# A change to a kernel

A Trainium2 kernel in raw Bass. Each change is traced through the code before it is run; then its result is given, and at the end why.

## The inputs

From the reference program:

~~~python
D_MODEL = 1024
BATCH = 1
SEQ = 512
DEPTH = 1
CHUNK = 64
N_PREV_CHUNKS = 8
BAND_CHUNKS = N_PREV_CHUNKS + 1
N_HEADS = 16
HEAD_DIM = 64
D_ATTN = N_HEADS * HEAD_DIM
D_CONV = D_MODEL
CONV_WIDTH = 3
MAX_REL = 256
D_FF = 4 * D_MODEL
N_BRANCHES = 2
EPS = 1e-6
NEG_INF = -1e30
Q_BLOCK = 128
SB_WIDTH = D_MODEL // 2
SB_HEAD_DIM = 64
SB_HEADS = SB_WIDTH // SB_HEAD_DIM
ML_WIDTH = D_MODEL - SB_WIDTH
ML_HEADS = 4
ML_HEAD_DIM = ML_WIDTH // ML_HEADS
MIX_WIDTH = SB_WIDTH + ML_WIDTH
CONV_WIDTH_2 = 4
IN_SIZES = (SB_WIDTH, SB_WIDTH, SB_WIDTH, 2 * ML_WIDTH, ML_WIDTH, ML_WIDTH, ML_HEADS, ML_HEADS)
IN_WIDTH = 3 * SB_WIDTH + 4 * ML_WIDTH + 2 * ML_HEADS
PEER_HEADS = 8
PEER_NKEYS = 128
PEER_EXPERTS = PEER_NKEYS * PEER_NKEYS
PEER_TOPK = 16
PEER_QDIM = 256
PEER_HALF = PEER_QDIM // 2
PEER_TOKEN_BLOCK = 128
N_MOD = 6
_drawn_inputs = setup_inputs
def setup_inputs(seed=0):
    out = dict(first_inputs(seed))
    for name, value in second_inputs(seed + 1).items():
        if name != "x":
            out[name + "_2"] = value
    return out
def setup_inputs(seed=0):
    import zlib
    import numpy as np
    out = dict(_drawn_inputs(seed))
    spreads = {}
    factors = {'q_norm_g': 7.044,
     'k_norm_g': 8.0,
     'conv_b': 3.798,
     'b_gate': 7.142,
     'g_norm1_2': 7.891,
     'b_igate_2': 64.0,
     'b_fgate_2': 3.47,
     'g_q_sb_2': 8.0,
     'g_k_sb_2': 8.0,
     'g_out_sb_2': 45.507,
     'g_out_ml_2': 29.055,
     'g_norm2_2': 12.988}
    for name, (base, spread) in spreads.items():
        noise = np.random.default_rng([zlib.crc32(name.encode()), seed]).standard_normal(out[name].shape)
        drawn = base * np.exp(spread * noise) if base else spread * noise
        out[name] = __import__('jax').numpy.asarray(drawn.astype(out[name].dtype))
    for name, factor in factors.items():
        out[name] = (out[name] * factor).astype(out[name].dtype)
    return out
~~~

## The kernel

This version passes the check below. Parts that the changes do not touch are left out, as marked.

~~~python
from contextlib import ExitStack
import concourse.bass as bass
from concourse import mybir
F32 = mybir.dt.float32
U32 = mybir.dt.uint32
ACT = mybir.ActivationFunctionType
ALU = mybir.AluOpType
AX = mybir.AxisListType
S, D, P = 512, 1024, 128
T, HALVES, TT = 256, 2, 2
KT = D // P
EPS = 1e-6
# ... lines 13 to 15 left out
NH2, HD2 = 8, 64
NML, HDML = 4, 128
SBW = NH2 * HD2
# ... lines 19 to 23 left out
VROW = NML * (HDML + 1)
E = 2 * (VROW - NML * HDML) / T
# ... lines 26 to 102 left out
ENTRIES = []
for _g, (_s0, _s1) in enumerate(GROUPS):
    ENTRIES += range(_s0, _s1)
# ... lines 106 to 112 stand in the diff
for _p, _e in enumerate(ENTRIES):
    _r = _p % NUV0 if _p < CHANGE else (_p - CHANGE + NUV0) % NUV1
    _fills[_r] += 1
# ... lines 116 to 135 left out
def build(nc, a, out):
    ctx = ExitStack()
    with ctx:
        def sb(name, shape, dt=F32):
            return ctx.enter_context(nc.sbuf_tensor(name, shape, dt))
        def sem(name):
            return ctx.enter_context(nc.semaphore(name))
        reg = sb("reg", [P, NUNIT * T])
        ring = sb("ring", [P, NRING, KT, BW])
        uv0 = sb("uv0", [P, NUV0, 2 * D])
# ... lines 146 to 153 left out
        after = sb("after", [P, 2 * P])
        iota16 = sb("iota16", [P, 16])
        singles = sb("singles", [P, 3])
        epsc, unused, q_gain = singles[:, 0:1], singles[:, 1:2], singles[:, 2:3]
        scr = sb("scr", [P, 4, T])
        rstd = sb("rstd", [P, T])
        spare = sb("spare", [P, 4, T])
        toep = sb("toep", [P, 2, 512])
        hroot = sb("hroot", [P, T])
# ... lines 163 to 169 left out
        mod = sb("mod", [P, 48])
# ... lines 171 to 176 left out
        mean_ml = ml_cols[:, 2, :].rearrange("p (e t) -> p e t", t=TT)
        mean_sb = sb("mean_sb", [P, 2 * TT * 4])
# ... lines 179 to 195 left out
        PS = ctx.enter_context(nc.psum_tensor("PS", [P, 8, 512], F32))
# ... lines 197 to 208 left out
        H = units(8, 8)
# ... lines 210 to 226 left out
        half_square = [rstd, hroot]
# ... lines 228 to 242 left out
        UV = [uv0[:, r, :] for r in range(NUV0)] + [ringf[:, r * 2 * D:(r + 1) * 2 * D] for r in range(NRING)]
# ... lines 244 to 263 left out
        def col(name, k=0):
            return par[:, COLS[name] + k:COLS[name] + k + 1]
        w_loaded = [sem(f"w_loaded{r}") for r in range(NRING)]
# ... lines 267 to 274 stand in the diff
        toep_loaded = [sem("toep_loaded0"), sem("toep_loaded1")]
        corner = sem("corner")
        rel_loaded, rel_turned, rel_stored, q_turned = (sem(n) for n in (
            "rel_loaded", "rel_turned", "rel_stored", "q_turned"))
        s_mm, s_max, s_exp, s_rinv, s_norm, p_xpose, p_copy, pv_mm, y_done = (sem(n) for n in (
            "s_mm", "s_max", "s_exp", "s_rinv", "s_norm", "p_xpose", "p_copy", "pv_mm", "y_done"))
        merge_a, merged_done, relu_sq = sem("merge_a"), sem("merged_done"), sem("relu_sq")
        silu_done, ada_acc, ada_mm, mod_done, gain_done = (sem(n) for n in (
            "silu_done", "ada_acc", "ada_mm", "mod_done", "gain_done"))
        conv2, tanh_qk, silu_qk, om_tanh, om_done, kv_stored, kv_loaded = (sem(n) for n in (
            "conv2", "tanh_qk", "silu_qk", "om_tanh", "om_done", "kv_stored", "kv_loaded"))
        gate_mm, gate_act, gate_row, b_xpose, b_copy, ones_col = (sem(n) for n in (
            "gate_mm", "gate_act", "gate_row", "b_xpose", "b_copy", "ones_col"))
        neg_done, z_mm, z_in, sb_ln, sb_sp, r_mm, sb_arg, sb_exp, y_mm, y2_copy = (sem(n) for n in (
            "neg_done", "z_mm", "z_in", "sb_ln", "sb_sp", "r_mm", "sb_arg", "sb_exp", "y_mm", "y2_copy"))
        ml_qk, ml_bc, ml_arg, ml_exp, ml_p, ml_mm, ml_abs, ml_max, ml_rec, ml_y, ml_sq = (sem(n) for n in (
            "ml_qk", "ml_bc", "ml_arg", "ml_exp", "ml_p", "ml_mm", "ml_abs", "ml_max", "ml_rec", "ml_y", "ml_sq"))
        y2_sq, y2_sum, mix_root, mix_rec, mix_norm, mix_xpose, mix_sb, mix_ml = (sem(n) for n in (
            "y2_sq", "y2_sum", "mix_root", "mix_rec", "mix_norm", "mix_xpose", "mix_sb", "mix_ml"))
        sub_loaded, sc_mm, sc_done, top_done, tok_xpose, tok_copy, x_stored = (sem(n) for n in (
            "sub_loaded", "sc_mm", "sc_done", "top_done", "tok_xpose", "tok_copy", "x_stored"))
        cand_done, best_done, gate_arg, gate_exp, gate_inv, gated, picked, routed = (sem(n) for n in (
            "cand_done", "best_done", "gate_arg", "gate_exp", "gate_inv", "gated", "picked", "routed"))
        dot_done, gelu_done, coef_done, diag_done, moe_mm, acc_done, fin_a, fin_b, stored = (sem(n) for n in (
            "dot_done", "gelu_done", "coef_done", "diag_done", "moe_mm", "acc_done", "fin_a", "fin_b", "stored"))
        stored_last = sem("stored_last")
        uv_in = [sem(f"uv_in{r}") for r in range(NUV1)]
# ... lines 302 to 307 left out
        def rms_bank(a_):
            return 6 if a_ == 4 else 4
# ... lines 310 to 399 left out
        def _(gp):
            gp.memset(ones_d[:, :], 1.0 / D).then_inc(consts, 1)
            gp.memset(epsc[:, :], EPS).then_inc(consts, 1)
# ... lines 403 to 458 left out
        def _(pe):
# ... lines 460 to 477 left out
            def weights_block(n, moving, token_major=False, first=True, last=True, fresh=None, single=False, steps=True,
                              ready=None):
                pe.wait_ge(w_loaded[n % NRING], 16 * (n // NRING + 1))
                for t in range(2):
                    if first and LANE_NO[n][t]:
                        pe.wait_ge(evac[LANE[n][t]], LANE_NO[n][t])
                    for k in range(KT):
                        if fresh is not None and t == 0:
                            pe.wait_ge(h_done, fresh + k + 1)
# ... lines 487 to 510 left out
            def h(k):
                return H[:, k, :]
            def rms(a_):
                for k in range(KT):
                    pe.wait_ge(rms_sq, KT * a_ + k + 1)
                    pe.matmul(PS[:, 4, 0:T], ones_d[:, :], scr[:, k % 4, :], start=k == 0, stop=k == KT - 1)\
                        .then_inc(rms_mm, 1)
            def rms_sum(a_, k):
                pe.wait_ge(rms_sq, KT * a_ + k + 1)
                pe.matmul(PS[:, rms_bank(a_), 0:T], ones_d[:, :], scr[:, k % 4, :], start=k == 0, stop=k == KT - 1)\
                    .then_inc(rms_mm, 1)
            def residual_blocks(kind, a_, moving, ready=None):
                j = 0
                for i in range(4):
                    for _ in weights_block(NO[1, kind, i], moving, ready=ready if i == 0 else None):
                        if j >= 3:
                            rms_sum(a_, j - 3)
                        j += 1
                for k in (5, 6, 7):
                    rms_sum(a_, k)
            def head_means(hf, which, j):
                at = NQK * hf + 8 * which + 2 * j
                if j == 0 and which:
                    pe.wait_ge(rt_done, 3 * hf + which)
                pe.wait_ge(sq_done, at + 2)
                for odd in range(2):
                    pe.matmul(PS[64 * odd:64 * odd + 64, 5, 0:T], half_sel[:, 6 - 2 * j:70 - 2 * j],
                              scr[:, 2 * (j % 2) + odd, :], start=j == 0, stop=j == 3, **LAX).then_inc(ms_done, 1)
# ... lines 539 to 545 stand in the diff
                    pe.matmul(PS[:, spread_bank(odd), 0:T], spread[o:o + 64, 2 * j:2 * j + 2, :].rearrange("p a b -> p (a b)"),
                              hroot[o:o + 64, :], start=True, stop=True, **LAX).then_inc(hb_done, 1)
            def attention(hf):
                k_, v = K[hf], V[hf]
# ... lines 550 to 616 left out
            def mixers(hf):
                _, _, ab = sb_bufs(hf)
                base, mb, nkt, R0 = NH2 * hf, NML * hf, 2 * hf + 2, 1024
                def logits(c):
                    o = HD2 * (c % 2)
# ... lines 622 to 625 left out
                    for kt in range(nkt):
                        at, qs = causal(hf, kt)
                        k_ = KS0[o:o + HD2, c // 2, kt * P:(kt + 1) * P] if hf and kt < 2 else \
                            KS[o:o + HD2, c // 2, (kt - 2 * hf) * P:(kt - 2 * hf + 1) * P]
                        mm = pe.matmul(PSF[:, at], k_, QS[o:o + HD2, c // 2, qs], start=kt % 2 == 0, stop=True, **LAX)
                    mm.then_inc(z_mm, 1)
                def sums(c):
                    a_ = ab[c % 3]
# ... lines 634 to 636 left out
                    for kt in range(nkt):
                        at, qs = causal(hf, kt)
                        mm = pe.matmul(PSF[:, R0 + at.start:R0 + at.stop], tri[:, :], a_[:, at],
                                       start=kt % 2 == 0, stop=True, **LAX)
                        for k2 in range(kt + 1, nkt):
                            at2, qs2 = causal(hf, k2)
                            mm = pe.matmul(PSF[:, R0 + at.start + qs2.start - qs.start:R0 + at.stop], ones_1[:, 0:P],
                                           a_[:, at2], start=False, stop=True, **LAX)
                    mm.then_inc(r_mm, 1)
                def values(c):
# ... lines 647 to 653 left out
                    for tt in range(TT):
                        c0 = P * tt + HD2 * (c % 2)
                        for kt in range(2 * hf + tt + 1):
                            vv = VS0[:, kt, :] if hf and kt < 2 else VS[:, kt - 2 * hf, :]
                            mm = pe.matmul(PS[:, 4, c0:c0 + HD2], ab[c % 3][:, causal_block(hf, kt, tt)],
                                           vv[:, c * HD2:(c + 1) * HD2], start=kt == 0, stop=kt == 2 * hf + tt, **LAX)
# ... lines 660 to 678 left out
                def ml_values(e):
# ... lines 680 to 686 left out
                    for tt in range(TT):
                        for kt in range(2 * hf + tt + 1):
                            vv = VL0[:, kt, :] if hf and kt < 2 else VL[:, kt - 2 * hf, :]
                            mm = pe.matmul(PS[:, 5, T * tt:T * tt + HDML + 1], wts[:, causal_block(hf, kt, tt)],
                                           vv[:, e * (HDML + 1):(e + 1) * (HDML + 1)],
# ... lines 692 to 747 left out
            def half(hf):
# ... lines 749 to 754 left out
                for which, kind in ((0, K1), (1, V1)):
                    for i in range(4):
                        for t in weights_block(NO[hf, kind, i], h, token_major=kind == V1):
                            j = 2 * i + t
                            if j == 0:
                                head_means(hf, which, 3)
                            elif kind == K1 and t == 0:
                                head_means(hf, 1, i - 1)
                            if 3 <= j < 7:
                                head_spreads(hf, which, j - 3)
# ... lines 765 to 814 left out
                for k in range(KT):
                    for g in range(2):
                        mm = pe.matmul(PS[32 * g:32 * g + NML, 7, 0:T], w_if[:, k, g * NML:(g + 1) * NML], H[:, k, :],
# ... lines 818 to 873 left out
                for g in range(8):
                    src, tt, part = H if g < 4 else X[hf], g % 4 // 2, g % 2
# ... lines 876 to 881 left out
                if hf == 0:
                    for g in range(2):
                        pe.wait_ge(tok_copy, 7 + g)
                        for j in range(4):
                            k = 40 + 4 * g + j
                            mm = pe.matmul(PS[:, 4 + g, j * P:(j + 1) * P], mod[:, k:k + 1].broadcast_to([P, P]),
# ... lines 888 to 896 left out
        def _(act):
            def expert_steps():
                for g in range(NG + 1):
                    if g:
                        act.wait_ge(coef_done, g)
                        for s in range(*GROUPS[g - 1]):
                            if on_pe(s):
# ... lines 904 to 906 left out
                                act.activation(diag[:, n % 4, :], ident[:, :], ACT.Copy, scale=coef[:, s % 16:s % 16 + 1])\
# ... lines 908 to 918 left out
            def gate_exps(item):
                act.wait_ge(gate_arg, item + 1)
                act.activation(soft_e[:, :], soft_e[:, :], ACT.Exp, accum_out=soft_sum[:, 0:1]).then_inc(gate_exp, 1)
# ... lines 922 to 935 left out
            def ready_for(func):
                act.activation(unused[:, :], epsc[:, :], func)
            def ready_for_soft():
                act.preload_act_table_set("natural_log_exp_and_others")
            def rms_square(a_, src, k):
                if k >= 4:
                    act.wait_ge(rms_mm, KT * a_ + k - 3)
# ... lines 943 to 956 stand in the diff
                            rms_square(a_, X[1], 2 * (i // per) + t)
# ... lines 958 to 973 stand in the diff
                    for t in range(2):
                        m = m0 + 2 * i + t
                        tile_wait(act, n, t)
# ... lines 977 to 984 left out
                    tick(hf, kind, i)
            def head_root(hf, which):
                at = NQK * hf + 8 * which
# ... lines 988 to 994 stand in the diff
                    for t in range(2):
                        j = 2 * i + t
                        tile_wait(act, n, t)
# ... lines 998 to 1008 left out
            def attention(hf):
                base = 2 * NH1 * hf
                def exps(i):
# ... lines 1012 to 1015 left out
                    act.activation(PROB[:, i % 4, 0:w], PROB[:, i % 4, 0:w], ACT.Exp, bias=negmax[:, i % 4:i % 4 + 1],
                                   scale=-1.0, accum_out=rowsum[:, i % 4:i % 4 + 1]).then_inc(s_exp, 1)
                def normalise(i):
                    w = (2 * hf + i % TT + 1) * P
                    act.wait_ge(s_rinv, base + i + 1)
                    act.activation(PROB[:, i % 4, 0:w], PROB[:, i % 4, 0:w], ACT.Copy, scale=rinv[:, i % 4:i % 4 + 1])\
# ... lines 1022 to 1031 left out
                def fill_tile(j):
                    kind, i, t = FILL1[j // 8], j % 8 // 2, j % 2
                    n = NO[hf, kind, i]
                    if kind != CP:
                        tile_wait(act, n, t)
                        dst, b = (GCM, 8) if kind == GC else (GA_[hf], 0)
                        act.activation(dst[:, j % 8, :], out_tile(n, t), ACT.Tanh, bias=half_b[:, b + j % 8:b + j % 8 + 1],
                                       scale=0.5).then_inc(evac_sem(n, t), 1)
# ... lines 1040 to 1060 left out
            def half(hf):
                act.wait_ge(rms_mm, KT * (4 * hf + 1))
# ... lines 1063 to 1069 left out
                ready_for(ACT.Exp)
# ... lines 1071 to 1091 left out
                            settle()
                    tick(hf, UP, i)
                if hf:
                    residual_squares(DN, 6)
# ... lines 1096 to 1101 stand in the diff
                        .then_inc(tanh_qk, 1)
                head_squares(hf, Q2, NQK * hf + 16, QS)
                head_squares(hf, K2, NQK * hf + 20, KS)
# ... lines 1105 to 1107 left out
                ready_for_soft()
                act.activation(row_a, row_a, ACT.Exp, scale=-1.0).then_inc(gate_act, 1)
                act.wait_ge(gate_act, 3 * hf + 2)
                act.activation(row_a, row_a, ACT.Ln, bias=ones_1[0:NML, 0:1]).then_inc(gate_act, 1)
# ... lines 1112 to 1127 left out
                ready_for_soft()
                def soft(c):
                    a_ = ab[c % 3]
# ... lines 1131 to 1133 left out
                    act.activation(a_, zb[c % 2], ACT.Abs).then_inc(sb_ln, 1)
                    act.wait_ge(sb_ln, 3 * (base + c) + 1)
                    act.activation(a_, a_, ACT.Exp, scale=-1.0).then_inc(sb_ln, 1)
                    act.wait_ge(sb_ln, 3 * (base + c) + 2)
                    act.activation(a_, a_, ACT.Ln, bias=ones_1[:, 0:1]).then_inc(sb_ln, 1)
# ... lines 1139 to 1143 left out
                def ml_exps(e):
                    act.wait_ge(ml_arg, 8 * hf + nkt * (e + 1))
                    act.activation(wts[:, 0:ncausal(hf)], wts[:, 0:ncausal(hf)], ACT.Exp).then_inc(ml_exp, 1)
# ... lines 1147 to 1152 left out
                def ml_abs_of(e):
                    act.wait_ge(ml_mm, mb + e + 1)
                    act.activation(den[:, e, :], PS[:, 5, :].rearrange("p (t x) -> p t x", x=T)[:, :, HDML], ACT.Abs)\
                        .then_inc(ml_abs, 1)
                def ml_scale(e):
                    act.wait_ge(ml_rec, mb + e + 1)
                    for tt in range(TT):
                        act.activation(mixed_tok(hf, 4 + e, tt), PS[:, 5, T * tt:T * tt + HDML], ACT.Copy,
                                       scale=den[:, e, tt:tt + 1]).then_inc(ml_y, 1)
                    for tt in range(TT):
# ... lines 1163 to 1165 left out
                        act.activation((scr, spare)[tt][:, 3, P:T], mixed_tok(hf, 4 + e, tt), ACT.Square,
                                       accum_out=mean_ml[:, e, tt:tt + 1]).then_inc(ml_sq, 1)
# ... lines 1168 to 1170 left out
                ready_for_soft()
# ... lines 1172 to 1176 left out
                ready_for_soft()
# ... lines 1178 to 1182 left out
                act.activation(em_cols[:, :, :], PS[:, 5, TT * NML:2 * TT * NML].rearrange("p (t h) -> p t h", h=NML), ACT.Exp,
                               scale=-1.0).then_inc(b_copy, 1)
                for c in range(NH2):
                    act.wait_ge(sb_arg, base + c + 1)
                    act.activation(ab[c % 3], zb[c % 2], ACT.Exp).then_inc(sb_exp, 1)
# ... lines 1188 to 1199 left out
                    if kind == VM:
                        dst = VL[:, t, :].rearrange("p (e x) -> p e x", x=HDML + 1)[:, 2 * i:2 * i + 2, 0:HDML]
                        act.activation(dst, out_tile(n, t).rearrange("p (e x) -> p e x", x=HDML), ACT.Copy)\
# ... lines 1203 to 1210 left out
                    if c >= 6:
                        for j in ((0, 1, 2), (3,))[c - 6]:
                            evac_wait(act, NO[hf, OM, j // 2], j % 2)
# ... lines 1214 to 1227 stand in the diff
                if hf:
                    residual_squares(WO2, 7)
# ... lines 1230 to 1235 stand in the diff
                                   PS[:, 4 + m % 2, 0:T].rearrange("p (t n) -> p t n", n=NK),
                                   ACT.Copy).then_inc(sc_done, 1)
                if hf == 0:
                    act.wait_ge(kv_stored, 16)
                for m in range(16):
# ... lines 1241 to 1253 left out
                    else:
                        settle()
                    if (hf, m) == (0, 7):
# ... lines 1257 to 1263 stand in the diff
                    if g < 8:
                        dst = (H2 if g < 4 else XSTAGE)[hf][:, g % 4 // 2, 512 * (g % 2):512 * (g % 2) + 512]
                    else:
# ... lines 1267 to 1280 left out
        def _(dve):
# ... lines 1282 to 1294 left out
            def routing(item):
# ... lines 1296 to 1302 left out
                dve.tensor_tensor(cand.rearrange("p (i j) -> p i j", j=TOPK), side_v[0].unsqueeze(2).broadcast_to(square),
                                  side_v[1].unsqueeze(1).broadcast_to(square), ALU.add).then_inc(cand_done, 1)
# ... lines 1305 to 1327 left out
                dve.tensor_reduce(picks[:, :, :].rearrange("p s k -> p (s k)"), oh, AX.X, ALU.add).then_inc(picked, 1)
                dve.wait_ge(picked, 5 * item + 5)
                dve.scalar_tensor_tensor(experts[:, 16 * it:16 * it + 16], picks[:, 0, :], float(NK), picks[:, 1, :],
                                         ALU.mult, ALU.add).then_inc(routed, 1)
            def gate_weights(item):
                it = item % 16
                dve.wait_ge(gate_exp, item + 1)
                dve.reciprocal(soft_sum[:, 1:2], soft_sum[:, 0:1]).then_inc(gate_inv, 1)
# ... lines 1336 to 1338 left out
            def dot_products(g):
# ... lines 1340 to 1342 left out
                for s in range(s0, s1):
                    u = UV[BUF[s]][:, 0:D]
                    dve.wait_ge(uv_in[BUF[s]], 16 * TIMES[s])
                    dve.tensor_tensor_reduce(out=u, in0=u, in1=H2[s // 256][:, s // NSLOT % 2, :], scale=1.0, scalar=0.0,
                                             op0=ALU.mult, op1=ALU.add, accum_out=dots[:, s % 16:s % 16 + 1])\
# ... lines 1348 to 1358 left out
            def accumulate(g):
                dve.wait_ge(coef_done, g + 1)
                for s in range(*GROUPS[g]):
                    if not on_pe(s):
# ... lines 1363 to 1370 left out
                        else:
                            dve.wait_ge(acc_done, n)
                            dve.scalar_tensor_tensor(acc[:, :], v, c, acc[:, :], ALU.mult, ALU.add).then_inc(acc_done, 1)
            def finish(t):
# ... lines 1375 to 1379 left out
                if shared:
                    dve.tensor_tensor(acc[:, :], PS[:, 6:8, :].rearrange("p b n -> p (b n)"), acc[:, :], ALU.add)\
# ... lines 1382 to 1386 left out
                dve.tensor_tensor(x, x, acc[:, :], ALU.add).then_inc(fin_b, 1)
            def merge_last():
                dve.wait_ge(moe_mm, PE_NO[NS])
                dve.wait_ge(acc_done, NS - 2 - PE_NO[NS - 2])
                dve.tensor_tensor(acc[:, :], PS[:, 6:8, :].rearrange("p b n -> p (b n)"), acc[:, :], ALU.add).then_inc(fin_a, 1)
            def finish_last():
# ... lines 1393 to 1395 left out
                for half_row in range(2):
# ... lines 1397 to 1399 left out
                    dve.tensor_tensor(x[:, cols], x[:, cols], acc[:, cols], ALU.add).then_inc(fin_b, 1)
# ... lines 1401 to 1428 left out
                for _ in range(TICKS[n]):
                    next(experts_dve)
            def only_ticks(hf, *kinds):
# ... lines 1432 to 1457 stand in the diff
                                         ALU.mult, ALU.mult).then_inc(hn_done, 1)
            def attention(hf):
                base = 2 * NH1 * hf
                def biased(i):
# ... lines 1462 to 1467 left out
                    dve.tensor_tensor_reduce(out=PROB[:, i % 4, 0:w], in0=PS[:, i % 3, 0:w],
                                             in1=toep[:, hd % 2, w - 1::-1], scale=1.0, scalar=-NEG,
                                             op0=ALU.add, op1=ALU.min, accum_out=negmax[:, i % 4:i % 4 + 1])\
                        .then_inc(s_max, 1)
                def inverse(i):
# ... lines 1473 to 1475 left out
                    dve.reciprocal(rinv[:, i % 4:i % 4 + 1], rowsum[:, i % 4:i % 4 + 1]).then_inc(s_rinv, 1)
# ... lines 1477 to 1479 left out
                def fill_tile(j):
                    kind, i, t = FILL1[j // 8], j % 8 // 2, j % 2
                    n = NO[hf, kind, i]
                    if kind == CP:
                        tile_wait(dve, n, t)
                        evac_wait(dve, NO[hf, GC, i], t)
                        dve.scalar_tensor_tensor(GCM[:, j % 8, :], GCM[:, j % 8, :], 1.0, out_tile(n, t),
                                                 ALU.add, ALU.mult).then_inc(evac_sem(n, t), 1)
# ... lines 1488 to 1505 left out
            def half(hf):
# ... lines 1507 to 1510 left out
                def modulation(kind):
                    for _, i in zip(range(N_ADA[kind]), ada):
# ... lines 1513 to 1515 left out
                        for k in range(1, KT):
                            dve.wait_ge(ada_acc, KT * i + k)
                            dve.scalar_tensor_tensor(ac, ring[:, n % NRING, k, :], silu_c[:, k:k + 1], ac, ALU.mult, ALU.add)\
                                .then_inc(ada_acc, 1)
                def mod_part(g):
                    c0, c1 = ((0, 2 * ADA_EARLY), (2 * ADA_EARLY, 48))[g]
                    dve.wait_ge(ada_mm, c1)
                    dve.tensor_tensor(mod[:, c0:c1], PS[:, 5, c0:c1], par[:, COLS["b_ada"] + c0:COLS["b_ada"] + c1], ALU.add)\
# ... lines 1524 to 1526 left out
                    dve.scalar_tensor_tensor(gs[:, g, :], mod[:, 24 * g + 8:24 * g + 16], 1.0, par[:, gain:gain + 8],
                                             ALU.add, ALU.mult).then_inc(gain_done, 1)
# ... lines 1529 to 1534 left out
                if hf == 0:
                    dve.wait_ge(rel_loaded, 16)
                    dve.tensor_scalar(REL, REL, -1.0, None, ALU.mult).then_inc(rel_turned, 1)
                    dve.tensor_scalar(q_gain[:, :], col("q_g"), -HD1 ** -0.5, None, ALU.mult).then_inc(q_turned, 1)
# ... lines 1539 to 1546 stand in the diff
                                head_scale(hf, which, j - 3, 1, tiles[:, 2 * j - 5, :], gain)
                        tick(hf, kind, i)
                        modulation(kind)
                if hf == 0:
# ... lines 1551 to 1572 left out
                for i in range(4):
                    n = NO[hf, BG, i]
                    for t in range(2):
# ... lines 1576 to 1580 left out
                        dve.tensor_scalar(c, UC[:, j, 2:T + 2], col("conv_w", 16 + j), col("conv_b", j), ALU.mult, ALU.add)\
                            .then_inc(conv_a, 1)
                        dve.wait_ge(conv_a, 2 * at + 1)
                        dve.scalar_tensor_tensor(c, UC[:, j, 1:T + 1], col("conv_w", 8 + j), c, ALU.mult, ALU.add)\
                            .then_inc(conv_a, 1)
                        dve.wait_ge(conv_a, 2 * at + 2)
                        dve.scalar_tensor_tensor(c, UC[:, j, 0:T], col("conv_w", j), c, ALU.mult, ALU.add).then_inc(conv_b, 1)
# ... lines 1588 to 1592 left out
                for i in range(4):
                    n = NO[hf, AP_, i]
                    for t in range(2):
# ... lines 1596 to 1599 left out
                        dve.scalar_tensor_tensor(tmp[:, j % 2, :], GA_[hf][:, j, :], 1.0, out_tile(n, t), ALU.add, ALU.mult)\
                            .then_inc(evac_sem(n, t), 1)
                        evac_wait(dve, n, t)
                        dve.tensor_tensor(GCM[:, j, :], GCM[:, j, :], tmp[:, j % 2, :], ALU.add).then_inc(merged_done, 1)
                    tick(hf, AP_, i)
                for i in range(4):
                    n = NO[hf, WO, i]
                    for t in range(2):
                        tile_wait(dve, n, t)
# ... lines 1609 to 1615 stand in the diff
                    for t in range(2):
                        k = 2 * (i // 4) + t
                        tile_wait(dve, n, t)
                        dve.tensor_tensor(x[:, k, :], out_tile(n, t), x[:, k, :], ALU.add).then_inc(evac_sem(n, t), 1)
                for i in range(16):
                    tick(hf, UP, i)
                    if (hf, i) == (0, 2):
                        mod_part(0)
                for i in range(16):
# ... lines 1625 to 1631 stand in the diff
                if hf == 0:
                    dve.memset(QKR[:, :, 0:3], 0.0).then_inc(carried, 1)
                else:
                    dve.tensor_copy(QKR[:, :, 0:3], qcarry[:, :, :]).then_inc(carried, 1)
                dve.wait_ge(carried, 8 if hf else 3)
                def conv(j):
# ... lines 1638 to 1643 left out
                    for back in (1, 2, 3):
                        dve.wait_ge(conv2, at + back)
                        dve.scalar_tensor_tensor(c, QKR[:, j, 3 - back:T + 3 - back], col("conv_w_2", 8 * (3 - back) + j), c,
                                                 ALU.mult, ALU.add).then_inc(conv2, 1)
                def silu(j):
                    dve.wait_ge(tanh_qk, 8 * hf + j + 1)
                    dst = (QM[hf] if j < 4 else KM)[:, j % 4, :]
                    dve.scalar_tensor_tensor(dst, dst, 1.0, tmp[:, j % 2, :], ALU.add, ALU.mult).then_inc(silu_qk, 1)
                dve.memset(VL.rearrange("p t (e x) -> p t e x", x=HDML + 1)[:, :, :, HDML], 1.0).then_inc(ones_col, 1)
                only_ticks(hf, Q2, K2)
                for g, row in enumerate((row_b, row_f)):
                    dve.wait_ge(gate_mm, 2 * hf + g + 1)
                    dve.tensor_scalar(row, PS[32 * g:32 * g + NML, 7, 0:T],
                                      par[32 * g:32 * g + NML, COLS["b_i"] + g:COLS["b_i"] + g + 1], None, ALU.add).then_inc(gate_row, 1)
                at = 8 * hf
                def gate_rows(part):
                    if part == 0:
# ... lines 1661 to 1664 left out
                        dve.tensor_tensor_scan(row_a, ones_1[0:NML, :], row_f, carry[:, 0:1] if hf else 0.0,
                                               ALU.mult, ALU.add).then_inc(gate_row, 1)
# ... lines 1667 to 1672 left out
                    if part == 2:
                        dve.wait_ge(gate_row, at + 6)
                        dve.tensor_tensor(row_f, row_a, row_c, ALU.add).then_inc(gate_row, 1)
# ... lines 1676 to 1690 left out
                def qk_scale(m):
                    head_scale(hf, 2, m // 2, m % 2, (QS if m < 4 else KS)[:, m % 4, :], col("q_g_2" if m < 4 else "k_g_2"))
                for j in range(8):
# ... lines 1694 to 1701 stand in the diff
                    else:
                        gate_rows(j)
                    if j == 3:
# ... lines 1705 to 1711 left out
                def logits_in(c):
# ... lines 1713 to 1715 left out
                    dve.scalar_tensor_tensor(zb[c % 2], PSF[:, 0:ncol], HD2 ** -0.5, neg, ALU.mult, ALU.add).then_inc(z_in, 1)
                def softplus(c):
                    dve.wait_ge(sb_ln, 3 * (base + c) + 3)
                    dve.scalar_tensor_tensor(ab[c % 3], zb[c % 2], 0.0, ab[c % 3], ALU.max, ALU.add).then_inc(sb_sp, 1)
                def ml_weights(e):
# ... lines 1721 to 1725 left out
                    for kt in range(nkt):
                        at_, qs = causal(hf, kt)
                        mask = neg[:, at_] if kt < 2 * hf else after[:, 0:at_.stop - at_.start]
                        dve.scalar_tensor_tensor(wts[:, at_], PS[:, 7, qs], b_cols[:, kt, e:e + 1], mask,
                                                 ALU.add, ALU.add).then_inc(ml_arg, 1)
                def ml_product(e):
                    dve.wait_ge(ml_exp, mb + e + 1)
                    dve.wait_ge(ml_qk, mb + e + 1)
                    dve.scalar_tensor_tensor(wts[:, 0:ncol], PSF[:, 0:ncol], 0.25 * HDML ** -0.5, wts[:, 0:ncol],
                                             ALU.mult, ALU.mult).then_inc(ml_p, 1)
                def ml_inverse(e):
# ... lines 1737 to 1740 left out
                    dve.reciprocal(den[:, e, :], den[:, e, :]).then_inc(ml_rec, 1)
                def pair_sums(pair):
                    dve.wait_ge(y2_copy, 4 * hf + pair + 1)
                    dve.tensor_reduce(mean_sb[:, 4 * pair:4 * pair + 4], half_square[pair % 2][:, :].rearrange("p (n d) -> p n d", d=HD2),
                                      AX.X, ALU.add).then_inc(y2_sum, 1)
# ... lines 1746 to 1750 left out
                for c in range(NH2):
# ... lines 1752 to 1763 left out
                    if c % 2:
                        tick(hf, VM if c < 4 else OM, c // 2 % 2)
                        ml_product(c // 2)
# ... lines 1767 to 1774 stand in the diff
                    y = mixed(hf, m).rearrange("p (n d) -> p n d", d=HD2)
                    dve.tensor_tensor(y, y, mean_sb[:, 4 * m:4 * m + 4].unsqueeze(2).broadcast_to([P, 4, HD2]), ALU.mult)\
                        .then_inc(mix_norm, 1)
# ... lines 1778 to 1785 stand in the diff
                    dve.tensor_tensor(y, y, mean_ml[:, e, :].unsqueeze(2).broadcast_to([P, TT, HDML]), ALU.mult)\
                        .then_inc(mix_norm, 1)
                for e in range(NML):
# ... lines 1789 to 1792 left out
                for i in range(4):
                    n = NO[hf, WO2, i]
                    for t in range(2):
                        j = 2 * i + t
                        tile_wait(dve, n, t)
# ... lines 1798 to 1804 stand in the diff
                        dve.wait_ge(sc_done, m + 1)
                        for tt in range(TT):
                            top_list(0, 16 * tt + m, TT * m + tt)
                    if m % 2 == 0:
                        tick(hf, PQ, m // 2)
                    if (hf, m) == (0, 5):
                        dve.wait_ge(top_done, 5 * 4)
                        routing(0)
# ... lines 1813 to 1826 stand in the diff
            assert ticked == [n for n in range(NB) if SEQ[n][1] != ADA]
            dve.wait_ge(tok_copy, 18)
            dve.wait_ge(sc_done, 32)
            for _ in experts_dve:
                pass
def kernel(**inputs):
# ... lines 1833 to 1839 stand in the diff
    def lay_block(kind, i):
        name, c0 = WHERE[kind]
        r0 = 0
# ... lines 1843 to 1877 left out
~~~

## The check

Each version is built for the chip and then run in the instruction-level simulator with its race detector on. The run must end, and the outputs must be finite and agree with the reference within bounds. A version can fail by a data race, a semaphore race, a deadlock, NaN or inf, wrong values, a read of memory that it has not written, or a refusal by the build. The simulator fills memory that was never written with NaN and refuses most reads of bytes that still belong to an earlier tile.

## Change 1, to the kernel above

~~~diff
--- before.py
+++ after.py
@@ -106,7 +106,7 @@
     if _g - 1 in END_GROUP:
         ENTRIES.append(-1 - END_GROUP.index(_g - 1))
 ENTRIES.append(-4)
-NUV0, NUV1, WIDE = 6, 16, 204
+NUV0, NUV1, WIDE = 7, 17, 204
 CHANGE = ENTRIES.index(WIDE)
 BUF, TIMES, BEFORE = {}, {}, {}
 _fills, _held = [0] * NUV1, [None] * NUV1
@@ -267,8 +267,8 @@
         tile_done = sem("tile_done")
         evac = [sem(f"evac{t}") for t in range(6)]
         x_loaded, par_loaded, w_if_loaded, consts = (sem(n) for n in ("x_loaded", "par_loaded", "w_if_loaded", "consts"))
-        rms_sq, rms_mm, rms_sqrt, rms_rec, h_pre, h_done = (sem(n) for n in (
-            "rms_sq", "rms_mm", "rms_sqrt", "rms_rec", "h_pre", "h_done"))
+        rms_sq, rms_mm, rms_ln, rms_rec, h_pre, h_done = (sem(n) for n in (
+            "rms_sq", "rms_mm", "rms_ln", "rms_rec", "h_pre", "h_done"))
         sq_done, ms_done, rt_done, rr_done, hb_done, hn_done = (sem(n) for n in (
             "sq_done", "ms_done", "rt_done", "rr_done", "hb_done", "hn_done"))
         halved, carried, conv_a, conv_b = sem("halved"), sem("carried"), sem("conv_a"), sem("conv_b")
@@ -539,7 +539,7 @@
             def head_spreads(hf, which, j):
                 if j == 0:
                     pe.wait_ge(rr_done, 3 * hf + which + 1)
-                else:
+                if hf or which or j:
                     pe.wait_ge(hn_done, NQK * hf + 8 * which + 2 * j)
                 for odd in range(2):
                     o = 64 * odd
@@ -943,14 +943,22 @@
                 act.activation(scr[:, k % 4, :], src[:, k, :], ACT.Square).then_inc(rms_sq, 1)
             def rms_root(a_):
                 act.wait_ge(rms_mm, KT * (a_ + 1))
-                act.wait_ge(h_done, KT * a_)
-                act.activation(rstd[:, :], PS[:, rms_bank(a_), 0:T], ACT.Sqrt, bias=epsc[:, :]).then_inc(rms_sqrt, 1)
+                if a_:
+                    act.wait_ge(h_done, KT * a_)
+                act.activation(rstd[:, :], PS[:, rms_bank(a_), 0:T], ACT.Ln, bias=epsc[:, :]).then_inc(rms_ln, 1)
+                act.wait_ge(rms_ln, a_ + 1)
+                act.activation(rstd[:, :], rstd[:, :], ACT.Exp, scale=-0.5).then_inc(rms_rec, 1)
+            def rms_shift(a_, g):
+                n0 = KT * (2 * (a_ // 4) + g)
+                for k in range(KT):
+                    act.wait_ge(h_pre, n0 + k + 1)
+                    act.activation(H[:, k, :], H[:, k, :], ACT.Identity, bias=mod[:, 24 * g + k:24 * g + k + 1]).then_inc(h_done, 1)
             def residual_squares(kind, a_):
                 per, last = COUNT[kind] // 4, COUNT[kind] - 1
                 for i in range(COUNT[kind]):
                     settle()
                     if i == last:
-                        ready_for(ACT.Sqrt)
+                        ready_for_soft()
                     if i % per == per - 1:
                         for t in range(2):
                             evac_wait(act, NO[1, kind, i], t)
@@ -958,16 +966,13 @@
                     tick(1, kind, i)
                 rms_root(a_)
             def rms_squares(a_, src, ready):
-                ready_for(ACT.Sqrt)
+                ready_for_soft()
                 for k in range(KT):
                     if k >= 4:
                         act.wait_ge(rms_mm, KT * a_ + k - 3)
                     ready(k)
                     act.activation(scr[:, k % 4, :], src[:, k, :], ACT.Square).then_inc(rms_sq, 1)
-                act.wait_ge(rms_mm, KT * (a_ + 1))
-                if a_:
-                    act.wait_ge(h_done, KT * a_)
-                act.activation(rstd[:, :], PS[:, 4, 0:T], ACT.Sqrt, bias=epsc[:, :]).then_inc(rms_sqrt, 1)
+                rms_root(a_)
             def head_squares(hf, kind, m0, raw, root=None):
                 for i in range(COUNT[kind]):
                     n = NO[hf, kind, i]
@@ -988,7 +993,9 @@
                 act.wait_ge(ms_done, at + 8)
                 if at:
                     act.wait_ge(hb_done, at)
-                act.activation(hroot[:, :], PS[:, 5, 0:T], ACT.Sqrt, bias=epsc[:, :]).then_inc(rt_done, 1)
+                act.activation(hroot[:, :], PS[:, 5, 0:T], ACT.Ln, bias=epsc[:, :]).then_inc(rt_done, 1)
+                act.wait_ge(rt_done, 3 * hf + which + 1)
+                act.activation(hroot[:, :], hroot[:, :], ACT.Exp, scale=-0.5).then_inc(rr_done, 1)
             def evacuate(hf, kind, dst, func=ACT.Copy, root=None, **kw):
                 for i in range(COUNT[kind]):
                     n = NO[hf, kind, i]
@@ -1096,6 +1103,7 @@
                 else:
                     only_ticks(hf, DN)
                     rms_squares(2, X[0], lambda k: evac_wait(act, NO[0, DN, 4 * (k // 2) + 3], k % 2))
+                rms_shift(4 * hf + 2, 0)
                 def tanh_half(j):
                     act.wait_ge(conv2, 4 * (8 * hf + j) + 4)
                     act.activation((QM[hf] if j < 4 else KM)[:, j % 4, :], tmp[:, j % 2, :], ACT.Tanh, scale=0.5)\
@@ -1214,14 +1222,18 @@
                             act.activation(OMT[:, j, :], OMT[:, j, :], ACT.Tanh, scale=0.5).then_inc(om_tanh, 1)
                     elif hf:
                         ready_for_soft()
-                ready_for(ACT.Sqrt)
+                ready_for_soft()
                 pair_copy(3)
                 act.wait_ge(y2_sum, 4 * (hf + 1))
-                act.activation(mean_sb[:, :], mean_sb[:, :], ACT.Sqrt, bias=epsc[:, :], scale=1.0 / HD2).then_inc(mix_root, 1)
+                act.activation(mean_sb[:, :], mean_sb[:, :], ACT.Ln, bias=epsc[:, :], scale=1.0 / HD2).then_inc(mix_root, 1)
+                act.wait_ge(mix_root, 2 * hf + 1)
+                act.activation(mean_sb[:, :], mean_sb[:, :], ACT.Exp, scale=-0.5).then_inc(mix_rec, 1)
                 ml_abs_of(NML - 1)
                 ml_scale(NML - 1)
                 act.wait_ge(ml_sq, 2 * NML * (hf + 1))
-                act.activation(mean_ml[:, :, :], mean_ml[:, :, :], ACT.Sqrt, bias=epsc[:, :], scale=1.0 / HDML).then_inc(mix_root, 1)
+                act.activation(mean_ml[:, :, :], mean_ml[:, :, :], ACT.Ln, bias=epsc[:, :], scale=1.0 / HDML).then_inc(mix_root, 1)
+                act.wait_ge(mix_root, 2 * hf + 2)
+                act.activation(mean_ml[:, :, :], mean_ml[:, :, :], ACT.Exp, scale=-0.5).then_inc(mix_rec, 1)
                 for m in range(4):
                     act.wait_ge(mix_xpose, 8 * hf + 2 * (m // 2) + 2)
                     act.activation(mixed(hf, m), mixed_bank(m), ACT.Copy, scale=col("g_out_sb", m)).then_inc(mix_sb, 1)
@@ -1230,6 +1242,7 @@
                 else:
                     only_ticks(hf, WO2)
                     rms_squares(3, X[0], lambda k: evac_wait(act, NO[0, WO2, k // 2], k % 2))
+                rms_shift(4 * hf + 3, 1)
                 def score_copy(m):
                     act.wait_ge(sc_mm, 16 * hf + m + 1)
                     act.activation(SCORES.rearrange("p (t m) n -> p t m n", m=16)[:, :, m, :],
@@ -1257,7 +1270,7 @@
                         gate_exps(0)
                 score_copy(15)
                 if hf == 0:
-                    ready_for(ACT.Sqrt)
+                    ready_for_soft()
                     rms_root(4)
                 for g in range(8 if hf else 10):
                     act.wait_ge(tok_xpose, 10 * hf + g + 1)
@@ -1432,26 +1445,16 @@
                 for kind in kinds:
                     for i in range(COUNT[kind]):
                         tick(hf, kind, i)
-            def rms_inverse(a_):
-                dve.wait_ge(rms_sqrt, a_ + 1)
-                dve.reciprocal(rstd[:, :], rstd[:, :]).then_inc(rms_rec, 1)
             def rms_scale(a_, src, gain):
                 dve.wait_ge(rms_rec, a_ + 1)
                 for k in range(KT):
                     dve.scalar_tensor_tensor(H[:, k, :], src[:, k, :], gain(k), rstd[:, :], ALU.mult, ALU.mult)\
                         .then_inc(h_done, 1)
             def rms_modulate(a_, g, src):
-                n0 = KT * (2 * (a_ // 4) + g)
                 dve.wait_ge(rms_rec, a_ + 1)
                 for k in range(KT):
                     dve.scalar_tensor_tensor(H[:, k, :], src[:, k, :], gs[:, g, k:k + 1], rstd[:, :],
                                              ALU.mult, ALU.mult).then_inc(h_pre, 1)
-                    dve.wait_ge(h_pre, n0 + k + 1)
-                    dve.tensor_scalar(H[:, k, :], H[:, k, :], mod[:, 24 * g + k:24 * g + k + 1], None, ALU.add)\
-                        .then_inc(h_done, 1)
-            def head_inverse(hf, which):
-                dve.wait_ge(rt_done, 3 * hf + which + 1)
-                dve.reciprocal(hroot[:, :], hroot[:, :]).then_inc(rr_done, 1)
             def head_scale(hf, which, j, odd, tile, gain):
                 dve.wait_ge(hb_done, NQK * hf + 8 * which + 2 * j + 2)
                 dve.scalar_tensor_tensor(tile, tile, gain, PS[:, spread_bank(odd), 0:T],
@@ -1539,8 +1542,6 @@
                     dve.wait_ge(q_turned, 1)
                 for which, kind, tiles, gain in ((0, K1, Q, q_gain[:, 0:1]), (1, V1, K[hf], col("k_g"))):
                     for i in range(4):
-                        if i == 1:
-                            head_inverse(hf, which)
                         for j in (2 * i, 2 * i + 1):
                             if 3 <= j < 7:
                                 head_scale(hf, which, j - 3, 0, tiles[:, 2 * j - 6, :], gain)
@@ -1609,7 +1610,6 @@
                         dve.scalar_tensor_tensor(x[:, 2 * i + t, :], out_tile(n, t), 0.5, x[:, 2 * i + t, :],
                                                  ALU.mult, ALU.add).then_inc(evac_sem(n, t), 1)
                     tick(hf, WO, i)
-                rms_inverse(4 * hf + 1)
                 rms_scale(4 * hf + 1, x, lambda k: col("norm2", k))
                 def residual(i):
                     n = NO[hf, DN, i]
@@ -1625,7 +1625,6 @@
                     if i % 4 == 3:
                         residual(i)
                     tick(hf, DN, i)
-                rms_inverse(4 * hf + 2)
                 rms_modulate(4 * hf + 2, 0, x)
                 if hf == 0:
                     mod_part(1)
@@ -1694,8 +1693,6 @@
                     conv(j)
                     if j:
                         silu(j - 1)
-                    if j == 2:
-                        head_inverse(hf, 2)
                     if j >= 4:
                         qk_scale(2 * (j - 4))
                         qk_scale(2 * (j - 4) + 1)
@@ -1767,8 +1764,6 @@
                     elif hf:
                         next(experts_dve)
                 pair_sums(3)
-                dve.wait_ge(mix_root, 2 * hf + 1)
-                dve.reciprocal(mean_sb[:, :], mean_sb[:, :]).then_inc(mix_rec, 1)
                 ml_inverse(NML - 1)
                 dve.wait_ge(mix_rec, 2 * hf + 1)
                 for m in range(4):
@@ -1778,8 +1773,6 @@
                 for i in range(4):
                     dve.wait_ge(om_tanh, 4 * hf + i + 1)
                     dve.tensor_scalar(OMT[:, i, :], OMT[:, i, :], 0.5, 0.5, ALU.mult, ALU.add).then_inc(om_done, 1)
-                dve.wait_ge(mix_root, 2 * hf + 2)
-                dve.reciprocal(mean_ml[:, :, :], mean_ml[:, :, :]).then_inc(mix_rec, 1)
                 dve.wait_ge(mix_rec, 2 * hf + 2)
                 for e in range(NML):
                     y = mixed(hf, 4 + e).rearrange("p (n d) -> p n d", d=HDML)
@@ -1798,7 +1791,6 @@
                         dve.scalar_tensor_tensor(x[:, j, :], out_tile(n, t), mod[:, 16 + j:17 + j], x[:, j, :],
                                                  ALU.mult, ALU.add).then_inc(evac_sem(n, t), 1)
                     tick(hf, WO2, i)
-                rms_inverse(4 * hf + 3)
                 rms_modulate(4 * hf + 3, 1, x)
                 for m in range(16):
                     if hf == 0:
@@ -1813,14 +1805,12 @@
                 if hf == 0:
                     gate_weights(0)
                     dve.wait_ge(top_done, 5 * 32)
-                    rms_inverse(4)
                     dve.wait_ge(tok_xpose, 4)
                     rms_scale(4, X[1], lambda k: col("norm1", k))
                     dve.wait_ge(tok_copy, 10)
             dve.wait_ge(par_loaded, 16)
             dve.tensor_scalar(half_b[:, :], par[:, COLS["b_gate"]:COLS["b_gate"] + 16], 0.5, None, ALU.mult).then_inc(halved, 1)
             dve.wait_ge(consts, 18)
-            rms_inverse(0)
             rms_scale(0, X[0], lambda k: col("norm1", k))
             half(0)
             half(1)
@@ -1833,7 +1823,7 @@
     import numpy as np
     import concourse.bacc as bacc
     from concourse.bass_utils import run_bass_kernel_spmd as run
-    nc = bacc.Bacc("TRN2", target_bir_lowering=False, num_devices=1)
+    nc = bacc.Bacc("TRN2", target_bir_lowering=False, num_devices=1, dynamic_dma_scratch_size=8192)
     def arr(name):
         v = np.asarray(inputs[name])
         return v[0] if name.endswith("_2") and v.ndim > 1 else v
~~~

### Trace

1. Hunks in order.
- `NUV0, NUV1` go 6,16 to 7,17: `uv0`, `UV`, `BUF`, `TIMES`, `BEFORE`, `uv_in`.
- `rms_sqrt` is renamed `rms_ln`.
- `head_spreads` on PE gains a `hn_done` wait at j == 0.
- `rms_root` becomes Ln plus Exp on `rstd`. New `rms_shift` on ACT writes `H`, reads `mod`, waits `h_pre`, increments `h_done`.
- `residual_squares` and `rms_squares` use `ready_for_soft`; the latter calls `rms_root`.
- `head_root` becomes Ln plus Exp on `hroot`, incrementing `rt_done` and `rr_done`.
- `rms_shift` is called for a_ = 4hf+2 and 4hf+3.
- `mean_sb` and `mean_ml` use Ln plus Exp, with `mix_root` and `mix_rec` on ACT.
- `rms_root(4)` gets the soft table.
- DVE loses `rms_inverse`, `head_inverse`, the two mean reciprocals and the shift in `rms_modulate`.
- `Bacc` gets `dynamic_dma_scratch_size=8192`.

2. Space. `uv0` is `[P, NUV0, 2 * D]` in F32, so one slot is 2048 * 4 = 8192 bytes per partition. The Trainium skill's SBUF page puts the DMA scratch at 16 KiB per partition, so 8192 leaves 8192 bytes free. Growth equals the release; the sum is unchanged at net zero. Whether the smaller ring can hold the gathers depends on lines left out. A row gather of 128 partitions over 16 engines is on the order of 8 or 16 data descriptors per engine and side plus one. No overflow can be shown from that.

3. Slots. `UV` has NUV0 + NRING entries in the line printed. `NUV0` and `NUV1` both grow by one, so `NUV1` matches the one new slot of `uv0`. Before `CHANGE`, `_r = _p % 7` uses 0..6. At `_p = CHANGE`, r = 7, and `UV[7]` is `ringf[:, 0:2048]`, the same first ring slot as before. Ten entries later r = 17 % 17 = 0. `_fills` and `_held` have 17 places. `dot_products` waits `uv_in[BUF[s]]` at `16 * TIMES[s]`, from the same tables. `uv_in` is sized by `NUV1`. The release waits lie in omitted lines; nothing printed carries a hard 6 or 16 for them.

4. Is `rstd` ordered? The new chain is Ln, `rms_ln` at a_+1, Exp, `rms_rec` at a_+1. The calls run a_ = 0 to 7 in order, with 4 at the end of half 0, so the counts agree. For a_ = 0 the `h_done` wait is skipped. For a_ = 3 the wait is `h_done >= 24`: 8 from `rms_scale(0)`, 8 from `rms_scale(1)`, 8 from `rms_shift(2, 0)`. Each shift follows its `h_pre`, so DVE has finished reading `rstd`. The bank is `rms_bank`: 4 for a_ 0..3, as in the removed line, and 6 for a_ = 4.

5. Shift counts. `n0 = KT * (2 * (a_ // 4) + g)`: a_=2 gives 0, a_=3 gives 8, a_=6 gives 16, a_=7 gives 24. The last wait is 24 + 8 = 32, matching four modulations of 8 increments. The in-place write waits for the DVE product of the same k. Bias is a [P,1] column in SBUF and Identity is a filler function in every set by the ScalarE page, so the operands are legal.

6. Who writes `mod` before ACT reads it? For g = 0, `mod_part(0)` runs at UP i == 2, ahead of `rms_modulate` on DVE, and its gain feeds the product that raises `h_pre`. For g = 1, columns 24..31 come from `mod_part(0)` too, which stands before `rms_modulate(3, 1, x)`. Could `mod_part(1)` overwrite columns 0..7 during shift 2? It writes `2 * ADA_EARLY` to 48; part 0 must already hold columns 0..15 for its shift and gain, so these are disjoint.

7. `h_done` now has two incrementing engines. DVE's 16 precede its first `h_pre`, on which ACT waits. ACT's 17..32 precede `rms_rec` 5, because `rms_root(4)` follows shift 3 on ACT, and DVE waits on `rms_rec` before 33..40. In half 1, DVE's 41..48 precede `h_pre` 17. No two sources can meet one wait.

8. `hroot`. PE waits `rr_done` at 3hf+which+1 and ACT raises it once per which: 1, 2, 3, then 4, 5, 6. The Ln waits `hb_done >= at`, so earlier spreads have read `hroot`. `rt_done` still follows the read of bank 5 that the next `head_means` must respect.

9. Removing `head_inverse` also removed a DVE order before the first spread. The reader of the spreads is `head_scale`, and PE now waits `hn_done` at 24hf + 8which if NQK is 24: 0 for the skipped first, 8, 16, then 24, 32, 40. DVE reaches each earlier. Could another DVE read be in that bank, such as the gate read of bank 7 before which = 2? `spread_bank` and the call of `head_root(hf, 2)` are left out, so neither a clash nor its absence is shown.

10. Means. Ln waits `y2_sum` 4(hf+1), `mix_root` becomes 2hf+1, and Exp raises `mix_rec` to 2hf+1; the `mean_ml` pair gives 2hf+2. DVE waits exactly these before multiplying. ACT then needs `ml_rec` for e = 3; DVE issues `ml_inverse(NML - 1)` ahead of its `mix_rec` wait. No cycle. exp(-0.5 ln(v + eps)) equals the reciprocal root, and eps keeps the argument positive; all-zero rows give 1000 in both forms.

11. Does the ACT wait on `h_pre` close a loop? DVE reaches `rms_modulate(6, 0, x)` after `tick(hf, DN, 15)`. ACT reaches the shift after the same tick and `rms_root`. Formerly ACT went on after `rms_root` to the wait for the next tile; now it stops at `h_pre` first. If DVE's last tick needed a gelu still pending in ACT, this would hang. The bodies of `settle`, `tick` and the DVE generator are left out; the printed `tick(1, kind, i)` stands before `rms_root`, so the steps appear issued by then. For half 0 there are no experts in that place, and DVE needs only `rms_rec`. This remains the open risk.

12. `rms_scale(4)` overwrites `H` after `tok_xpose >= 4` and `rms_rec` 5, hence after shift 3 and the PE transposes. Any unseen use of the old name `rms_sqrt` would stop the build; none is printed.

13. Weighing. No printed line gives a fault. The riskiest new access is ACT's in-place write of `H`, closed by `act.wait_ge(h_pre, n0 + k + 1)`. The remaining doubts are a hang through expert steps, then an unordered bank read in step 9. The forecast is a pass.

Verdict before the run: it passes the check (chance of passing: 67 in 100).

### Result

The version passed the check. It also gave the right result on a Trainium2 chip.

## Why change 1 passed

A near version failed with a data race:

~~~text
PsumBankConflict: PSUM bank conflict (core 0): PE WRITE(PS) and the earlier DVE READ(PS) both use PSUM bank 4, partitions 0-31, and nothing orders them: the earlier instruction is DVE instruction #76 and engine PE is only synchronized with DVE instructions through #75.
[cut]
~~~

From that version to this one:

~~~diff
--- before.py
+++ after.py
@@ -540,5 +540,5 @@
                 if j == 0:
                     pe.wait_ge(rr_done, 3 * hf + which + 1)
-                else:
+                if hf or which or j:
                     pe.wait_ge(hn_done, NQK * hf + 8 * which + 2 * j)
                 for odd in range(2):
~~~

The easiest place to break was PE's reuse of the banks given by `spread_bank(odd)`. Before the change, DVE's `head_inverse` raised `rr_done`, so `pe.wait_ge(rr_done, 3 * hf + which + 1)` also ordered PE behind the `head_scale` reads that DVE had finished earlier. Now ACT raises `rr_done` after its Exp, and ACT does not wait for `hn_done` there. At j == 0 of which = 1 in half 0 that wait says nothing about DVE's last two reads.

The line that keeps it right is `if hf or which or j:`, which lets the first spread also wait `hn_done` at `NQK * hf + 8 * which + 2 * j`. For which = 1 in half 0 that is 8, the count after all eight `head_scale` reads of which = 0.

The near version had `else:`. Its j = 3 spread had waited only for 6, and j = 0 of the next group waited on ACT alone. Its message reports PE writing bank 4 over the read of DVE #76 while PE was ordered only through #75. The pair is likely a j = 0 spread of a later group and one of the last two `head_scale` reads of the group before, which the wait for 6 leaves uncovered; the message does not name the lines, and `spread_bank` is left out. The rule comes from the message, and the Trainium skill's PSUM page agrees: guard PSUM by bank and quadrant.

The trace in hindsight. The forecast was right. Step 9 decided it: the lost DVE order, and the `hn_done` values 8, 16, 24, 32, 40 that replace it, recount correctly. Step 13 ranked the in-place write of `H` as riskiest, whereas the near run points at the spread banks; the trace named those last, after the hang through the expert steps.

Steps 2, 3, 6, 9 and 11 leaned on left-out lines: the descriptor load, NRING, `ADA_EARLY`, `spread_bank`, and the bodies of `settle` and `tick`. The pass settles in the simulator the scratch size, the hang through the expert steps and the doubt about bank 7. The separate chip run gave the right result, which shows no hang in that run.

To carry over. When the increment of a semaphore moves from one engine to another, list what each waiter also got from the old engine's program order, such as finished reads of a PSUM bank, and find the explicit wait that now covers it.
